# Reordered start-up of the mixer: weight and parameter loads, memory-norm squares, SSM rotation tables, and the first drive matmuls

A Trainium2 kernel in raw Bass, reviewed for correctness before it was run.

## The reference

~~~python
import math
import jax, jax.numpy as jnp
from jax import lax
import numpy as np
D_MODEL = 1024
BATCH = 1
SEQ = 256
DEPTH = 1
ATT_WIDTH = D_MODEL // 2
ATT_HEAD_DIM = 64
ATT_HEADS = ATT_WIDTH // ATT_HEAD_DIM
MOBA_BLOCK = 256
MOBA_TOPK = 3
MOBA_QCHUNK = 64
SSM_WIDTH = D_MODEL // 2
SSM_GROUP = 16
SSM_GROUPS = SSM_WIDTH // SSM_GROUP
SSM_STATE = 64
IN_WIDTH = 3 * ATT_WIDTH + SSM_WIDTH + 2 * D_MODEL
MEM_LEN = 256
XATTN_HEADS = 4
XATTN_HEAD_DIM = D_MODEL // 8
XATTN_WIDTH = XATTN_HEADS * XATTN_HEAD_DIM
N_EXPERTS = 32
EXPERT_TOPK = 4
D_FF = D_MODEL
SWIGLU_LIMIT = 7.0
SWIGLU_ALPHA = 1.702
MOE_BLOCK = 256
RMS_EPS = 1e-6
NEG_INF = -1e30
kernel_name = "hybrid_moba_s5_xattn_moe_layer"
def rmsnorm(x, g):
    xf = x.astype(jnp.float32)
    y = xf * lax.rsqrt(jnp.mean(xf * xf, axis=-1, keepdims=True) + RMS_EPS)
    return (y * g.astype(jnp.float32)).astype(x.dtype)
def moba_attention(q, k, v):
    B, H, S, Dh = q.shape
    nb = -(-S // MOBA_BLOCK)
    sp = nb * MOBA_BLOCK
    pad = ((0, 0), (0, 0), (0, sp - S), (0, 0))
    q, k, v = jnp.pad(q, pad), jnp.pad(k, pad), jnp.pad(v, pad)
    kb = k.reshape(B, H, nb, MOBA_BLOCK, Dh)
    vb = v.reshape(B, H, nb, MOBA_BLOCK, Dh)
    kmean = jnp.mean(kb.astype(jnp.float32), axis=3)
    topk = min(MOBA_TOPK, nb)
    nc = sp // MOBA_QCHUNK
    qc = q.reshape(B, H, nc, MOBA_QCHUNK, Dh).transpose(2, 0, 1, 3, 4)
    scale = Dh ** -0.5
    gather_blocks = jax.vmap(jax.vmap(lambda blocks, idx: blocks[idx]))
    def chunk(args):
        qi, ci = args
        qf = qi.astype(jnp.float32)
        start = ci * MOBA_QCHUNK
        own = start // MOBA_BLOCK
        qpos = start + jnp.arange(MOBA_QCHUNK)
        gate = jnp.einsum('bhqd,bhnd->bhqn', qf, kmean)
        gate = jnp.where(jnp.arange(nb) < own, gate, NEG_INF)
        _, sel = lax.top_k(gate, topk)
        valid = sel < own
        ks = gather_blocks(kb, sel)
        vs = gather_blocks(vb, sel)
        s_sel = jnp.einsum('bhqd,bhqkjd->bhqkj', qf, ks.astype(jnp.float32)) * scale
        s_sel = jnp.where(valid[..., None], s_sel, NEG_INF).reshape(B, H, MOBA_QCHUNK, topk * MOBA_BLOCK)
        k_own = lax.dynamic_index_in_dim(kb, own, axis=2, keepdims=False)
        v_own = lax.dynamic_index_in_dim(vb, own, axis=2, keepdims=False)
        s_own = jnp.einsum('bhqd,bhjd->bhqj', qf, k_own.astype(jnp.float32)) * scale
        kpos = own * MOBA_BLOCK + jnp.arange(MOBA_BLOCK)
        s_own = jnp.where(kpos[None, :] <= qpos[:, None], s_own, NEG_INF)
        p = jax.nn.softmax(jnp.concatenate([s_sel, s_own], axis=-1), axis=-1)
        p_sel = p[..., :topk * MOBA_BLOCK].reshape(B, H, MOBA_QCHUNK, topk, MOBA_BLOCK)
        p_own = p[..., topk * MOBA_BLOCK:]
        out = (jnp.einsum('bhqkj,bhqkjd->bhqd', p_sel, vs.astype(jnp.float32))
               + jnp.einsum('bhqj,bhjd->bhqd', p_own, v_own.astype(jnp.float32)))
        return out.astype(q.dtype)
    outs = lax.map(chunk, (qc, jnp.arange(nc)))
    return outs.transpose(1, 2, 0, 3, 4).reshape(B, H, sp, Dh)[:, :, :S]
def s5_ssm(u, a_re, a_im, log_dt, b_re, b_im, c_re, c_im, d_skip):
    B, S, G, C = u.shape
    uf = u.astype(jnp.float32)
    lam = lax.complex(jnp.minimum(a_re.astype(jnp.float32), -1e-4), a_im.astype(jnp.float32))
    dt = jnp.exp(log_dt.astype(jnp.float32))[:, None]
    lam_bar = jnp.exp(lam * dt)
    b_c = lax.complex(b_re.astype(jnp.float32), b_im.astype(jnp.float32))
    c_c = lax.complex(c_re.astype(jnp.float32), c_im.astype(jnp.float32))
    b_bar = ((lam_bar - 1.0) / lam)[..., None] * b_c
    bu = jnp.einsum('gpc,bsgc->sbgp', b_bar, uf.astype(jnp.complex64))
    a = jnp.broadcast_to(lam_bar[None, None], (S, 1, G, SSM_STATE))
    def combine(left, right):
        a1, b1 = left
        a2, b2 = right
        return a1 * a2, a2 * b1 + b2
    _, xs = lax.associative_scan(combine, (a, bu), axis=0)
    y = jnp.einsum('gcp,sbgp->bsgc', c_c, xs).real + d_skip.astype(jnp.float32) * uf
    return y.astype(u.dtype)
def hybrid_mixer(h, g, w_in, a_re, a_im, log_dt, b_re, b_im, c_re, c_im, d_skip,
                 w_glu, w_proj_a, w_out):
    B, S, _ = h.shape
    n = rmsnorm(h, g)
    z = n @ w_in
    splits = [ATT_WIDTH, 2 * ATT_WIDTH, 3 * ATT_WIDTH, 3 * ATT_WIDTH + SSM_WIDTH,
              3 * ATT_WIDTH + SSM_WIDTH + D_MODEL]
    q, k, v, u, ga, gb = jnp.split(z, splits, axis=-1)
    to_heads = lambda t: t.reshape(B, S, ATT_HEADS, ATT_HEAD_DIM).transpose(0, 2, 1, 3)
    ya = moba_attention(to_heads(q), to_heads(k), to_heads(v))
    ya = ya.transpose(0, 2, 1, 3).reshape(B, S, ATT_WIDTH) @ w_proj_a
    yb = s5_ssm(u.reshape(B, S, SSM_GROUPS, SSM_GROUP), a_re, a_im, log_dt,
                b_re, b_im, c_re, c_im, d_skip).reshape(B, S, SSM_WIDTH)
    zb = jax.nn.gelu(yb) @ w_glu
    yb = zb[..., :D_MODEL] * jax.nn.sigmoid(zb[..., D_MODEL:])
    merged = jax.nn.sigmoid(ga) * ya + jax.nn.sigmoid(gb) * yb
    return merged @ w_out
def cross_attention(h, mem, g, g_mem, w_xq, w_xkv, w_xo):
    B, S, _ = h.shape
    M = mem.shape[1]
    n = rmsnorm(h, g)
    mn = rmsnorm(mem, g_mem)
    q = (n @ w_xq).reshape(B, S, XATTN_HEADS, XATTN_HEAD_DIM)
    kv = mn @ w_xkv
    k = kv[..., :XATTN_WIDTH].reshape(B, M, XATTN_HEADS, XATTN_HEAD_DIM)
    v = kv[..., XATTN_WIDTH:].reshape(B, M, XATTN_HEADS, XATTN_HEAD_DIM)
    s = jnp.einsum('bshd,bmhd->bhsm', q, k).astype(jnp.float32) * (XATTN_HEAD_DIM ** -0.5)
    p = jax.nn.softmax(s, axis=-1).astype(v.dtype)
    o = jnp.einsum('bhsm,bmhd->bshd', p, v).reshape(B, S, XATTN_WIDTH)
    return o @ w_xo
def moe_ffn(x2, w_router, b_router, w_gu, b_gu, w_dn, b_dn):
    T, D = x2.shape
    logits = (x2 @ w_router + b_router).astype(jnp.float32)
    top_v, top_i = lax.top_k(logits, EXPERT_TOPK)
    gates = jax.nn.softmax(top_v, axis=-1)
    N = T * EXPERT_TOPK
    e_flat = top_i.reshape(N)
    order = jnp.argsort(e_flat)
    e_sorted = e_flat[order]
    tok_sorted = order // EXPERT_TOPK
    gate_sorted = gates.reshape(N)[order]
    counts = jnp.bincount(e_flat, length=N_EXPERTS)
    starts = jnp.cumsum(counts) - counts
    padded = ((counts + MOE_BLOCK - 1) // MOE_BLOCK) * MOE_BLOCK
    pends = jnp.cumsum(padded)
    pstarts = pends - padded
    dest = pstarts[e_sorted] + jnp.arange(N) - starts[e_sorted]
    nblk = -(-N // MOE_BLOCK) + N_EXPERTS
    buf = jnp.zeros((nblk * MOE_BLOCK, D), x2.dtype).at[dest].set(x2[tok_sorted])
    blk_expert = jnp.clip(jnp.searchsorted(pends, jnp.arange(nblk) * MOE_BLOCK, side='right'),
                          0, N_EXPERTS - 1)
    def expert_block(args):
        xb, e = args
        gu = xb @ w_gu[e] + b_gu[e]
        gate = jnp.minimum(gu[:, :D_FF], SWIGLU_LIMIT)
        up = jnp.clip(gu[:, D_FF:], -SWIGLU_LIMIT, SWIGLU_LIMIT)
        hid = (up + 1.0) * gate * jax.nn.sigmoid(SWIGLU_ALPHA * gate)
        return hid @ w_dn[e] + b_dn[e]
    out = lax.map(expert_block, (buf.reshape(nblk, MOE_BLOCK, D), blk_expert)).reshape(nblk * MOE_BLOCK, D)
    y = out[dest] * gate_sorted.astype(out.dtype)[:, None]
    return jax.ops.segment_sum(y, tok_sorted, num_segments=T)
def setup_inputs(seed: int = 0) -> dict:
    key = jax.random.key(seed)
    ks = jax.random.split(key, 32)
    L = DEPTH
    f32 = jnp.float32
    nrm = lambda k, shape, scale: jax.random.normal(k, shape, f32) * scale
    gain = lambda k, shape: 1.0 + 0.02 * jax.random.normal(k, shape, f32)
    return {
        "x": nrm(ks[0], (BATCH, SEQ, D_MODEL), 1.0),
        "mem": nrm(ks[1], (BATCH, MEM_LEN, D_MODEL), 1.0),
        "g_mix": gain(ks[2], (L, D_MODEL)),
        "w_in": nrm(ks[3], (L, D_MODEL, IN_WIDTH), D_MODEL ** -0.5),
        "a_re": -0.5 + nrm(ks[4], (L, SSM_GROUPS, SSM_STATE), 0.01),
        "a_im": math.pi * jnp.arange(SSM_STATE, dtype=f32)[None, None, :]
                + nrm(ks[5], (L, SSM_GROUPS, SSM_STATE), 0.01),
        "log_dt": jax.random.uniform(ks[6], (L, SSM_GROUPS), f32, math.log(1e-3), math.log(1e-1)),
        "b_re": nrm(ks[7], (L, SSM_GROUPS, SSM_STATE, SSM_GROUP), (2 * SSM_GROUP) ** -0.5),
        "b_im": nrm(ks[8], (L, SSM_GROUPS, SSM_STATE, SSM_GROUP), (2 * SSM_GROUP) ** -0.5),
        "c_re": nrm(ks[9], (L, SSM_GROUPS, SSM_GROUP, SSM_STATE), (2 * SSM_STATE) ** -0.5),
        "c_im": nrm(ks[10], (L, SSM_GROUPS, SSM_GROUP, SSM_STATE), (2 * SSM_STATE) ** -0.5),
        "d_skip": nrm(ks[11], (L, SSM_GROUPS, SSM_GROUP), 1.0),
        "w_glu": nrm(ks[12], (L, SSM_WIDTH, 2 * D_MODEL), SSM_WIDTH ** -0.5),
        "w_proj_a": nrm(ks[13], (L, ATT_WIDTH, D_MODEL), ATT_WIDTH ** -0.5),
        "w_out": nrm(ks[14], (L, D_MODEL, D_MODEL), D_MODEL ** -0.5),
        "g_xattn": gain(ks[15], (L, D_MODEL)),
        "g_mem": gain(ks[16], (L, D_MODEL)),
        "w_xq": nrm(ks[17], (L, D_MODEL, XATTN_WIDTH), D_MODEL ** -0.5),
        "w_xkv": nrm(ks[18], (L, D_MODEL, 2 * XATTN_WIDTH), D_MODEL ** -0.5),
        "w_xo": nrm(ks[19], (L, XATTN_WIDTH, D_MODEL), XATTN_WIDTH ** -0.5),
        "g_moe": gain(ks[20], (L, D_MODEL)),
        "w_router": nrm(ks[21], (L, D_MODEL, N_EXPERTS), D_MODEL ** -0.5),
        "b_router": nrm(ks[22], (L, N_EXPERTS), 0.01),
        "w_gu": nrm(ks[23], (L, N_EXPERTS, D_MODEL, 2 * D_FF), D_MODEL ** -0.5),
        "b_gu": nrm(ks[24], (L, N_EXPERTS, 2 * D_FF), 0.01),
        "w_dn": nrm(ks[25], (L, N_EXPERTS, D_FF, D_MODEL), D_FF ** -0.5),
        "b_dn": nrm(ks[26], (L, N_EXPERTS, D_MODEL), 0.01),
        "g_final": gain(ks[27], (D_MODEL,)),
    }
def reference(x, mem, g_mix, w_in, a_re, a_im, log_dt, b_re, b_im, c_re, c_im, d_skip,
              w_glu, w_proj_a, w_out, g_xattn, g_mem, w_xq, w_xkv, w_xo,
              g_moe, w_router, b_router, w_gu, b_gu, w_dn, b_dn, g_final):
    h = x
    for l in range(DEPTH):
        h = h + hybrid_mixer(h, g_mix[l], w_in[l], a_re[l], a_im[l], log_dt[l], b_re[l], b_im[l],
                             c_re[l], c_im[l], d_skip[l], w_glu[l], w_proj_a[l], w_out[l])
        h = h + cross_attention(h, mem, g_xattn[l], g_mem[l], w_xq[l], w_xkv[l], w_xo[l])
        n = rmsnorm(h, g_moe[l]).reshape(-1, D_MODEL)
        h = h + moe_ffn(n, w_router[l], b_router[l], w_gu[l], b_gu[l], w_dn[l], b_dn[l]).reshape(h.shape)
    return rmsnorm(h, g_final)
_drawn_inputs = setup_inputs
def setup_inputs(seed=0):
    import zlib
    import numpy as np
    out = dict(_drawn_inputs(seed))
    spreads = {}
    factors = {'g_mix': 2.851,
     'a_re': 64.0,
     'c_im': 4.448,
     'g_xattn': 8.0,
     'g_mem': 4.612,
     'b_gu': 44.001,
     'b_dn': 50.538,
     'g_final': 9.724,
     'g_moe': 5.639,
     'b_router': 8.0}
    for name, (base, spread) in spreads.items():
        noise = np.random.default_rng([zlib.crc32(name.encode()), seed]).standard_normal(out[name].shape)
        drawn = base * np.exp(spread * noise) if base else spread * noise
        out[name] = __import__('jax').numpy.asarray(drawn.astype(out[name].dtype))
    for name, factor in factors.items():
        out[name] = (out[name] * factor).astype(out[name].dtype)
    return out
~~~

## The kernel before

This version passed the check below.

Parts that the change does not touch are left out, as marked.

~~~python
from contextlib import ExitStack
import concourse.bass as bass
from concourse import mybir
F32 = mybir.dt.float32
BF16 = mybir.dt.bfloat16
I32 = mybir.dt.int32
U32 = mybir.dt.uint32
ALU = mybir.AluOpType
ACT = mybir.ActivationFunctionType
AX = mybir.AxisListType.X
P = 128
D = 1024
S = 256
TT = S // P
KD = D // P
HEADS, DH = 8, 64
XH, XDH = 4, 128
G, NS, GC = 32, 64, 16
PAIRS = G // 2
QG = 4
E, TOPK, FF = 32, 4, 1024
SLOTS = 64
ROUNDS = S // SLOTS
AHEAD = 16
HALF = 512
EPS = 1e-6
NEG = -1e30
LIMIT, ALPHA = 7.0, 1.702
ROUND = 12582912.0
TWO_PI = 6.2831850
OFF = 16384.0
FW = 6
SLOT = 2048
STEPS = PAIRS + 2
MM = 4
R_ARE, R_LDT, R_DSK, R_AIM, R_GAIN = 0, 32, 48, 64, 80
N_ROWS = R_GAIN + 4 * KD
# ... lines 38 to 55 left out
def units():
    def tiles(name, t):
        return [((name, t, kq), "dve") for kq in range(2)]
    out = tiles("nT", 0) + [(("rows",), "dve")] + tiles("nT", 1)
    out += [(("u", c), "act") for c in range(4)] + [(("q", c), "act") for c in range(4)]
    out += [(("Bd", 0), "dve"), (("Bd", 1), "dve"), (("C", 0), "dve"), (("C", 1), "dve")]
    out += [(("k", c), "act") for c in range(4)] + [(("v", hf, t), "act") for hf in range(2) for t in range(TT)]
    for j in range(STEPS):
# ... lines 64 to 88 left out
def build_layer(nc, x, mem, g_mix, w_in, a_re, a_im, log_dt, b_re, b_im, c_re, c_im, d_skip, w_glu, w_proj_a,
# ... lines 90 to 99 left out
    with ExitStack() as ctx:
        sem_names = {}
        def sem(name):
            sem_names[name] = ctx.enter_context(nc.semaphore(name))
# ... lines 104 to 107 left out
        arena = ctx.enter_context(nc.sbuf_tensor("arena", [P, total], F32))
# ... lines 109 to 135 left out
        a0 += 3072
        Bd = at(a0, 1024).rearrange("p (w q m) -> p w q m", w=2, q=QG)
        a0 += 1024
        assert a0 <= ring0 + 24576
# ... lines 140 to 151 left out
        xn_base = take(TT * D)
        xn = at(xn_base, TT * D).rearrange("p (t n) -> p t n", t=TT)
        xpT = at(xn_base, 2048).rearrange("p (b m s) -> p b m s", b=4, m=TT)
        nT_base = take(KD * S)
        nT = at(nT_base, KD * S).rearrange("p (k s) -> p k s", k=KD)
        attnT = at(take(4 * S), 4 * S).rearrange("p (c s) -> p c s", c=4)
        kx_base = take(4 * S)
# ... lines 159 to 162 left out
        mergedT = at(merged_base, KD * S).rearrange("p (k s) -> p k s", k=KD)
        junk = at(merged_base, TT * D).rearrange("p (t n) -> p t n", t=TT)
        n2T = at(merged_base, KD * S).rearrange("p (k s) -> p k s", k=KD)
        xp = at(merged_base, 2048).rearrange("p (b t s) -> p b t s", b=4, t=TT)
# ... lines 167 to 196 left out
        topi = ctx.enter_context(nc.sbuf_tensor("topi", [P, TT, 8], U32))
        topf = at(take(16), 16).rearrange("p (t e) -> p t e", t=TT)
        brt = at(take(E), E)
        rounds_i = ctx.enter_context(nc.sbuf_tensor("rounds_i", [P, 1], I32))
# ... lines 201 to 213 left out
        GT = moe(S)
# ... lines 215 to 220 left out
        psum = ctx.enter_context(nc.psum_tensor("psum", [P, 8, HALF], F32))
        BU, Y, DN = 4, 6, 7
        own_bank = {("logits", 0): BU, ("logits", 1): BU + 1, ("pos",): DN, ("GT",): BU}
        x_in = [sem(f"x_in{t}") for t in range(TT)]
        mem_in, rows_in, b_in, c_in = sem("mem_in"), sem("rows_in"), sem("b_in"), sem("c_in")
        w_in_s = [sem(f"weights_in{s}") for s in range(FW)]
        router_in, gfin_in = sem("router_in"), sem("gfin_in")
# ... lines 228 to 230 left out
        rows_used = sem("rows_used")
        mm = sem("mm")
        unit_read = {"dve": sem("dve_read"), "act": sem("act_read")}
        sq = sem("sq")
# ... lines 235 to 264 left out
        def ready(eng, u):
            eng.wait_ge(mm, number[u] + 1)
        def evacuated(eng, u):
            eng.wait_ge(unit_read[reader[u]], rank[u] + 1)
        def later_rounds(eng, body):
# ... lines 270 to 277 left out
                sp.wait_ge(gu_used, (i - 2) * KD + k + 1)
                sp.dma_start(gu_slots[b][k], w_gu[0].rearrange("e (k p) n -> (e k) p n", p=P)
                             [bass.ds(e * KD + k, 1)].rearrange("a p n -> p (a n)")).then_inc(gu_in[b][k], 16)
        def dn_loads(sp, i, e):
            for k in range(FF // P):
                sp.wait_ge(dn_used, (i - 1) * (FF // P) + k + 1)
                sp.dma_start(dn_ring[k], w_dn[0].rearrange("e (k p) n -> (e k) p n", p=P)
                             [bass.ds(e * (FF // P) + k, 1)].rearrange("a p n -> p (a n)")).then_inc(dn_in[k], 16)
        def rest_of_loads(sp, first):
            with sp.Fori(0, E // 2 - 1) as e2:
                for b in range(2):
                    e = e2 * 2 + b
                    gu_loads(sp, first + e + 2, e + 2, b)
                    dn_loads(sp, first + e + 1, e + 1)
            dn_loads(sp, first + E - 1, E - 1)
        @block.sync
        def _(sp):
            for t in range(TT):
                sp.dma_start(h[:, t, :], x[0, t * P:(t + 1) * P, :]).then_inc(x_in[t], 16)
            def load(n):
                name, cut, c = order[n]
                if n >= FW:
                    if last_user[n - FW] is None:
                        sp.wait_ge(rows_used, last_user[:n - FW + 1].count(None))
                    else:
                        ready(sp, last_user[n - FW])
                w, dst = weights[name], front[n % FW]
                if cut == "rows":
                    sp.dma_start(dst.rearrange("p (k n) -> p k n", k=2),
                                 w.rearrange("(k p) n -> p k n", p=P)[:, c:c + 2, :]).then_inc(w_in_s[n % FW], 16)
                else:
                    k = 8 if cut == "cols" else 4
                    sp.dma_start(dst.rearrange("p (k n) -> p k n", k=k),
                                 w.rearrange("(k p) n -> p k n", p=P)[:, :, c:c + SLOT // k]).then_inc(w_in_s[n % FW], 16)
            load(0)
            sp.wait_ge(cleared, 1)
            for r, src in ((R_ARE, a_re[0].rearrange("(j two) p -> j two p", two=2)),
                           (R_AIM, a_im[0].rearrange("(j two) p -> j two p", two=2))):
                sp.dma_start(rows[r:r + PAIRS, :].rearrange("j (two p) -> j two p", two=2), src).then_inc(rows_in, 16)
            sp.dma_start(ldt[R_LDT:R_LDT + PAIRS, :], log_dt[0].rearrange("(j two) -> j two", two=2)).then_inc(rows_in, 16)
            for i, g in enumerate((g_mix, g_xattn, g_mem, g_moe)):
                sp.dma_start(rows[R_GAIN + i * KD:R_GAIN + (i + 1) * KD, :], g[0].rearrange("(k p) -> k p", p=P)).then_inc(rows_in, 16)
            sp.dma_start(rows[R_DSK:R_DSK + QG, :].rearrange("q (g c) -> q g c", c=GC),
                          d_skip[0].rearrange("(q g) c -> q g c", q=QG)).then_inc(rows_in, 16)
            load(1)
            sp.wait_ge(cleared, 3)
            for w, b in enumerate((b_re, b_im)):
                for two in range(2):
                    sp.dma_start(b_raw[two * NS:(two + 1) * NS, w, :, two * GC:(two + 1) * GC],
                                 b[0].rearrange("(j two) p c -> two p j c", two=2)[two]).then_inc(b_in, 16)
            for w, c in enumerate((c_re, c_im)):
                for dup in range(2):
                    sp.dma_start(c_raw[:, w, :, dup * NS:(dup + 1) * NS],
                                 c[0].rearrange("(q g) c p -> (g c) q p", q=QG)).then_inc(c_in, 16)
            for n in range(2, FW):
                load(n)
            ready(sp, ("nT", 1, 1))
            for t in range(TT):
                sp.dma_start(xn[:, t, :], mem[0, t * P:(t + 1) * P, :]).then_inc(mem_in, 16)
            for n in range(FW, len(order)):
                load(n)
            sp.wait_ge(merged_s, KD)
            for part in range(3):
                sp.dma_start(bgu_raw[part * E:(part + 1) * E, :], b_gu[0]).then_inc(bgu_in, 16)
            for k in range(KD):
                sp.dma_start(gu_even[k], w_gu[0, 0, k * P:(k + 1) * P, :]).then_inc(gu_in[0][k], 16)
            for k in range(FF // P):
                sp.dma_start(dn_ring[k], w_dn[0, 0, k * P:(k + 1) * P, :]).then_inc(dn_in[k], 16)
            sp.dma_start(router, w_router[0].rearrange("(k p) e -> p k e", p=P)).then_inc(router_in, 16)
            sp.dma_start(bdn[0:E, :], b_dn[0]).then_inc(router_in, 16)
            sp.dma_start(brt[0:1, :], b_router).then_inc(router_in, 16)
            for k, place in enumerate(gu_odd):
                if k == 0:
                    ready(sp, ("xq", 3))
                elif k == 2:
                    sp.wait_ge(bgu_s, 1)
                elif k == 3:
                    ready(sp, ("xo", TT - 1, 1))
                elif k == 6:
# ... lines 357 to 374 left out
        def _(pool):
# ... lines 376 to 402 left out
            for j in range(PAIRS):
# ... lines 404 to 407 left out
                else:
                    evacuated(pool, ("C", 1))
                for w in range(2):
                    last = gp.tensor_tensor(prod[:, j % 4, w], state[:, j % 2],
# ... lines 412 to 418 left out
            pool.wait_ge(gu_used, KD + 1)
            pool.dma_start(gfin, g_final.partition_broadcast(P)).then_inc(gfin_in, 16)
            root(5)
        @block.scalar
        def _(act):
            sa = nc.scalar
            def squares(t, src, scratch):
                sa.activation(scratch, src, ACT.Square, accum_out=stat[:, t:t + 1]).then_inc(sq, 1)
            act.wait_ge(cleared, 2)
            sa.activation(stat[:, 42:43], stat[:, 43:44], ACT.Square)
            for t in range(TT):
                act.wait_ge(x_in[t], 16)
                squares(t, h[:, t, :], junk[:, t, :])
            def evacuate(u, dst, scale=1.0, func=ACT.Copy, part=slice(0, P)):
                ready(act, u)
                sa.activation(dst, psum[part, bank_of(u), 0:dst.free_size()], func, scale=scale).then_inc(unit_read["act"], 1)
            act.wait_ge(par_s, 1)
            sa.activation(par[:, 3], cols[:, R_LDT:R_LDT + 16], ACT.Tanh, scale=1.0 / 16).then_inc(apar_s, 1)
            act.wait_ge(par_s, 2)
            sa.activation(par[:, 5], par[:, 4], ACT.Tanh, scale=0.5).then_inc(apar_s, 1)
            act.wait_ge(par_s, 3)
            for w in range(2):
                last = sa.activation(par[:, 8 + w], par[:, 6 + w], ACT.Sin, scale=TWO_PI)
            sa.activation(par[:, 10], par[:, 13], ACT.Sin, scale=TWO_PI / 2).then_inc(apar_s, 1)
            def turn(g):
                act.wait_ge(ang_s, g + 1)
                t = turns[:, 4 * g:4 * g + 4].rearrange("p j c s -> p (j c s)")
                sa.activation(t, t, ACT.Sin, scale=TWO_PI).then_inc(turn_s, 1)
            for c in range(4):
                evacuate(("u", c), uT[:, c, :])
            for c in range(4):
                evacuate(("q", c), qT[:, c, :])
            for c in range(4):
                evacuate(("k", c), kT[:, c, :])
            for hf in range(2):
                for t in range(TT):
                    evacuate(("v", hf, t), v_sb[:, t, hf * 256:(hf + 1) * 256])
                turn(hf)
            act.wait_ge(mem_in, 32)
            for t in range(TT):
                squares(t, xn[:, t, :], junk[:, t, :])
            turn(2)
            turn(3)
            def exps(hd):
                act.wait_ge(smax_s, hd + 1)
                b = sc[:, hd % 2]
                sa.activation(b[:, 0:P], b[:, 0:P], ACT.Exp, bias=stat[:, 12:13] if hd % 2 == 0 else stat[:, 14:15],
                              accum_out=stat[:, 16 + 2 * (hd % 2):17 + 2 * (hd % 2)])
                sa.activation(b[:, P:384], b[:, P:384], ACT.Exp, bias=stat[:, 13:14] if hd % 2 == 0 else stat[:, 15:16],
                              accum_out=stat[:, 17 + 2 * (hd % 2):18 + 2 * (hd % 2)]).then_inc(exp_s, 1)
            def gelu_square(q):
                act.wait_ge(gl1, q + 1)
                sa.activation(gtmp, yskip, ACT.Square).then_inc(gl2, 1)
            def gelu_tanh(q):
                act.wait_ge(gl3, q + 1)
                sa.activation(gtmp, gtmp, ACT.Tanh, scale=0.7978845608028654).then_inc(gl2, 1)
            for j in range(STEPS):
                if j % 2 == 0 and j < PAIRS:
                    exps(j // 2)
                if j % 2 == 0 and j >= 2:
                    hd = j // 2 - 1
                    if hd:
                        ready(act, ("O", hd - 1))
                    evacuate(("T", hd), scT)
                if j % 2 == 1 and j >= 3:
                    hd = (j - 3) // 2
                    part = slice(DH * (hd % 2), DH * (hd % 2) + DH)
                    evacuate(("O", hd), attnT[part, hd // 2, :], part=part)
                if j < PAIRS:
                    evacuate(("z", j), gates[:, j, :], scale=0.5, func=ACT.Tanh)
                if j % 4 == 1 and 5 <= j < PAIRS:
                    gelu_square((j - 5) // 4)
                if j % 4 == 2 and 5 <= j < PAIRS:
                    gelu_tanh((j - 6) // 4)
            gelu_square(3)
            gelu_tanh(3)
# ... lines 495 to 498 left out
            for t in range(TT):
                evacuated(act, ("out", t, 1))
                squares(t, h[:, t, :], xn[:, t, :])
            for c in range(4):
                evacuate(("xk", c), kxT[:, c, :])
# ... lines 504 to 523 left out
            for t in range(TT):
                evacuated(act, ("xo", t, 1))
                squares(t, h[:, t, :], xn[:, t, :])
            for t in range(TT):
                act.wait_ge(rt1, t + 1)
# ... lines 529 to 570 left out
            for t in range(TT):
                act.wait_ge(acc_s, t + 1)
                squares(t, psum[:, 2 * t:2 * t + 2, :].rearrange("p b n -> p (b n)"), xn[:, t, :])
        @block.vector
        def _(dve):
# ... lines 576 to 581 left out
            def normalise(n, t, src):
                dve.wait_ge(rstd_s, 2 * n + t - 1)
                ve.tensor_scalar(xn[:, t, :], src[:, t, :], stat[:, 4 + t:5 + t], None, ALU.mult).then_inc(xn_s, 1)
            def transposed(name, g, t, dst):
                for kq in range(2):
# ... lines 587 to 601 left out
            fence()
            transposed("nT", 0, 0, nT)
            fence().then_inc(read, 1)
            are, dt, lre, frac = par[:, 0], par[:, 1], par[:, 4], par[:, 2]
            ve.tensor_scalar(are, cols[:, R_ARE:R_ARE + 16], -1e-4, None, ALU.min).then_inc(par_s, 1)
            transposed("nT", 0, 1, nT)
            dve.wait_ge(apar_s, 1)
            def one_over_ratio(dst, t, tmp):
# ... lines 610 to 689 left out
            fence()
            reduce(turn_b, turn_b, big)
            for c, add in ((0, 0.25), (1, 0.0)):
                reduce(turn_a[:, :, c, :], ta, big, add)
            fence()
            def angles(g):
                js = slice(4 * g, 4 * g + 4)
                four = turns[:, js].rearrange("p j c s -> p (j c s)")
                for c in range(2):
                    ve.tensor_tensor(turns[:, js, c, :].rearrange("p j (a b) -> p j a b", a=16),
                                     turn_a[:, js, c, :].unsqueeze(3).broadcast_to((P, 4, 16, 16)),
                                     turn_b[:, js, :].unsqueeze(2).broadcast_to((P, 4, 16, 16)), ALU.add)
                fence()
                ve.tensor_scalar(whole, four, ROUND, ROUND, ALU.add, ALU.subtract)
                fence()
                ve.tensor_tensor(four, four, whole, ALU.subtract).then_inc(ang_s, 1)
            angles(0)
            for w in range(2):
                u = ("Bd", w)
                ready(dve, u)
                ve.tensor_copy(Bd[:, w], psum[:, bank_of(u), :].rearrange("p (q m) -> p q m", q=QG)).then_inc(read, 1)
            for w in range(2):
                u = ("C", w)
                ready(dve, u)
                for two in range(2):
                    sl = slice(two * NS, (two + 1) * NS)
                    src = psum[sl, bank_of(u), :].rearrange("p (j m) -> p j m", j=PAIRS)[:, :, two * GC:(two + 1) * GC]
                    dst = Ct[sl, :, :, two * GC:(two + 1) * GC]
                    if w == 0:
                        ve.tensor_copy(dst[:, 0], src)
                        last = ve.tensor_scalar(dst[:, 1], src, -1.0, None, ALU.mult)
                    else:
                        last = ve.tensor_scalar(dst[:, 2], src, -1.0, None, ALU.mult)
                last.then_inc(read, 1)
            for g in range(1, 4):
                angles(g)
            for t in range(TT):
                mean_square(2, t)
            for t in range(TT):
                normalise(2, t, xn)
            def scan(j):
                bank = BU + j % 2
                dve.wait_ge(bu_s, j + 1)
                dve.wait_ge(turn_s, j // 4 + 1)
                bu = psum[:, bank, :].rearrange("p (c s) -> p c s", c=2)
                ve.tensor_tensor(m_cos, bu, turns[:, j, 0, :].unsqueeze(1).broadcast_to((P, 2, S)), ALU.mult)
                ve.tensor_tensor(m_sin, bu, turns[:, j, 1, :].unsqueeze(1).broadcast_to((P, 2, S)), ALU.mult).then_inc(bu_read, 1)
                fence()
                ve.tensor_tensor(drive[:, 0], m_cos[:, 0], m_sin[:, 1], ALU.add)
                ve.tensor_tensor(drive[:, 1], m_cos[:, 1], m_sin[:, 0], ALU.subtract)
                fence()
                if j >= 2:
                    dve.wait_ge(prod_s, j - 1)
                for c in range(2):
                    last = ve.tensor_tensor_scan(state[:, j % 2, c], decay[:, j:j + 1].broadcast_to((P, S)), drive[:, c],
                                                 0.0, ALU.mult, ALU.add)
                last.then_inc(state_s, 1)
            def softmax_head(hd):
                u = ("S", hd)
                ready(dve, u)
                b = sc[:, hd % 2]
                if hd >= 2:
                    dve.wait_ge(mm, number[("T", hd - 2)] + 1)
                ve.scalar_tensor_tensor(b, psum[:, bank_of(u), 0:384], DH ** -0.5, mask, ALU.mult, ALU.add).then_inc(read, 1)
                fence()
                o = 12 + 2 * (hd % 2)
                ve.reduce_max(stat[:, 8:9], b[:, 0:P], AX)
                ve.reduce_max(stat[:, 9:10], b[:, P:384], AX)
                fence()
                ve.tensor_scalar(stat[:, o:o + 2], stat[:, 8:10], -1.0, None, ALU.mult).then_inc(smax_s, 1)
            def normalise_head(hd):
                dve.wait_ge(exp_s, hd + 1)
                b = sc[:, hd % 2]
                o = 16 + 2 * (hd % 2)
                ve.reciprocal(stat[:, 10:12], stat[:, o:o + 2])
# ... lines 765 to 781 left out
            for j in range(STEPS):
# ... lines 783 to 795 left out
                if j == PAIRS:
                    for t in range(TT):
                        transposed("memT", 2, t, nT)
            for c in range(KD):
                if c == 4:
# ... lines 801 to 804 left out
                ready(dve, u)
                evacuated(dve, ("z", PAIRS - 1))
                ve.scalar_tensor_tensor(gates[:, c, :], gates[:, c, :], 1.0, psum[:, bank_of(u), 0:S],
                                        ALU.add, ALU.mult).then_inc(read, 1)
            for c in range(KD):
                u = ("zb", c)
                evacuated(dve, ("zg", c))
                fence()
                ve.scalar_tensor_tensor(yskip, sc[:, c % 2, 0:S], 1.0, psum[:, bank_of(u), 0:S],
# ... lines 814 to 839 left out
            for hd in range(XH):
                evacuated(dve, ("XS", hd))
                ve.reciprocal(xstat[:, 24 + 2 * hd:26 + 2 * hd], xstat[:, 16 + 2 * hd:18 + 2 * hd])
                fence()
# ... lines 844 to 856 left out
            last.then_inc(bgu_s, 1)
            residual_norm("xo", 4, ("n3T", 3, 0, nT))
            transposed("n3T", 3, 1, nT)
            for part in range(3):
                rs = slice(part * E, (part + 1) * E)
# ... lines 862 to 963 left out
        def _(pe):
            te = nc.tensor
            done_blocks = [0]
            def open_unit(u):
                if number[u] >= MM:
                    evacuated(pe, plan[number[u] - MM][0])
                return psum[:, bank_of(u), :]
            def transposes(name, n_norm, t):
                for kq in range(2):
                    ps = open_unit((name, t, kq))
                    pe.wait_ge(xn_s, 2 * n_norm + t - 1)
                    for k in range(4):
                        last = te.transpose(ps[:, k * P:(k + 1) * P], xn[:, t, (4 * kq + k) * P:(4 * kq + k + 1) * P], ident)
                    last.then_inc(mm, 1)
            def next_block():
                n = done_blocks[0]
                done_blocks[0] += 1
                arrived(pe, n)
                return front[n % FW]
            def column_unit(u, w, c, rhs, kn):
                ps = open_unit(u)
                for k in range(kn):
                    last = te.matmul(ps[:, 0:S], w[:, k, c * P:(c + 1) * P], rhs[:, k, :], start=(k == 0), stop=(k == kn - 1))
                last.then_inc(mm, 1)
            pe.wait_ge(consts, 1)
            transposes("nT", 1, 0)
            ps = open_unit(("rows",))
            pe.wait_ge(ldt_rows, 1)
            te.transpose(ps[:, 0:N_ROWS], rows[0:N_ROWS, :], ident[0:N_ROWS, 0:N_ROWS]).then_inc(mm, 1)
            transposes("nT", 1, 1)
            def parameters():
                for w in range(2):
                    ps = open_unit(("Bd", w))
                    pe.wait_ge(bbar_s, 1)
                    for q in range(QG):
                        last = te.transpose(ps[:, q * P:(q + 1) * P], b_bar[:, w, 4 * q:4 * q + 4, :].rearrange("p j c -> p (j c)"), ident)
                    last.then_inc(mm, 1)
                for w in range(2):
                    ps = open_unit(("C", w))
                    pe.wait_ge(c_in, 64)
                    for q in range(QG):
                        last = te.transpose(ps[:, q * P:(q + 1) * P], c_raw[:, w, q, :], ident)
                    last.then_inc(mm, 1)
            evacuated(pe, ("nT", 1, 1))
            for name in ("u", "q", "k"):
                for hf in range(2):
                    w = next_block().rearrange("p (k n) -> p k n", k=KD)
                    for c in range(2):
                        column_unit((name, 2 * hf + c), w, c, nT, KD)
                if name == "q":
                    parameters()
            for hf in range(2):
                w = next_block().rearrange("p (k n) -> p k n", k=KD)
                for t in range(TT):
                    u = ("v", hf, t)
                    ps = open_unit(u)
                    for k in range(KD):
                        last = te.matmul(ps[:, 0:256], nT[:, k, t * P:(t + 1) * P], w[:, k, :], start=(k == 0), stop=(k == KD - 1))
                    last.then_inc(mm, 1)
            evacuated(pe, ("Bd", 1))
            def drive_in(j):
                if j >= 2:
                    pe.wait_ge(bu_read, j - 1)
                if j % 4 == 0:
                    evacuated(pe, ("u", j // 4))
                o = 32 * (j % 4)
                for w in range(2):
                    last = te.matmul(psum[:, BU + j % 2, w * S:(w + 1) * S], Bd[o:o + 32, w, j // 4, :],
                                     uT[o:o + 32, j // 4, :], start=True, stop=True)
                last.then_inc(bu_s, 1)
            def y_out(q):
                pe.wait_ge(prod_s, 4 * (q + 1))
                if q == 0:
                    evacuated(pe, ("C", 1))
                else:
                    pe.wait_ge(gl1, q)
                for n, (w, m, c) in enumerate(((0, 0, 0), (2, 0, 1), (1, 1, 1), (2, 1, 0))):
                    for jj in range(4):
                        last = te.matmul(psum[32 * jj:32 * jj + 32, Y, 0:S], Ct[:, w, 4 * q + jj, :], prod[:, jj, m, c, :],
                                         start=(n == 0), stop=(n == 3))
                last.then_inc(y_s, 1)
            def scores(hd):
                ps = open_unit(("S", hd))
                o, c = DH * (hd % 2), hd // 2
                if hd % 2 == 0:
                    evacuated(pe, ("k", c))
                te.matmul(ps[:, 0:P], qT[o:o + DH, c, 0:P], kT[o:o + DH, c, 0:P], start=True, stop=True)
                te.matmul(ps[:, P:384], qT[o:o + DH, c, P:S], kT[o:o + DH, c, :], start=True, stop=True).then_inc(mm, 1)
            def probs_T(hd):
                ps = open_unit(("T", hd))
                pe.wait_ge(prob_s, hd + 1)
                b = sc[:, hd % 2]
                for n in range(3):
                    last = te.transpose(ps[:, n * P:(n + 1) * P], b[:, n * P:(n + 1) * P], ident)
                last.then_inc(mm, 1)
            def weighted(hd):
                open_unit(("O", hd))
                evacuated(pe, ("T", hd))
                evacuated(pe, ("v", 1, 1))
                o = DH * (hd % 2)
                ps = psum[o:o + DH, bank_of(("O", hd)), :]
                te.matmul(ps[:, 0:S], v_sb[:, 0, hd * DH:(hd + 1) * DH], scT[:, 0:S], start=True, stop=False)
                te.matmul(ps[:, P:S], v_sb[:, 1, hd * DH:(hd + 1) * DH], scT[:, S:384], start=False, stop=True).then_inc(mm, 1)
            for j in range(STEPS):
                if j < PAIRS:
                    drive_in(j)
                if j % 2 == 0 and j < PAIRS:
                    scores(j // 2)
                if j % 2 == 0 and j >= 2:
                    probs_T(j // 2 - 1)
                if j % 2 == 1 and j >= 3:
                    weighted((j - 3) // 2)
                if j < PAIRS:
                    if j % 2 == 0:
                        w = next_block().rearrange("p (k n) -> p k n", k=KD)
                    column_unit(("z", j), w, j % 2, nT, KD)
                if j == PAIRS:
                    for t in range(TT):
                        transposes("memT", 2, t)
                if j % 4 == 0 and 4 <= j < PAIRS:
                    y_out((j - 4) // 4)
            evacuated(pe, ("O", HEADS - 1))
            for hf in range(2):
                w = next_block().rearrange("p (k n) -> p k n", k=4)
                for c in range(4):
                    column_unit(("ya", 4 * hf + c), w, c, attnT, 4)
                if hf == 0:
                    y_out(3)
            pe.wait_ge(gelu_s, 4)
            for hf in range(2):
                wa = next_block().rearrange("p (k n) -> p k n", k=4)
                wb = next_block().rearrange("p (k n) -> p k n", k=4)
                for c in range(4):
                    column_unit(("zb", 4 * hf + c), wa, c, geluT, 4)
                    column_unit(("zg", 4 * hf + c), wb, c, geluT, 4)
            def rows_out(name, src, blocks, source_ready):
                ws = [next_block().rearrange("p (k n) -> p k n", k=2) for _ in range(blocks)]
                for t in range(TT):
                    for hf in range(2):
                        open_unit((name, t, hf))
                    for k in range(2 * blocks):
                        source_ready(k)
                        for hf in range(2):
# ... lines 1107 to 1109 left out
                            if k == 2 * blocks - 1:
                                last.then_inc(mm, 1)
                        if t == TT - 1 and k % 2 == 1 and k < 2 * blocks - 1:
                            last.then_inc(rows_used, 1)
            rows_out("out", mergedT, 4, lambda k: pe.wait_ge(merged_s, k + 1))
            transposes("n2T", 3, 0)
            for hf in range(2):
                w = next_block().rearrange("p (k n) -> p k n", k=KD)
                for c in range(2):
                    if hf == c == 0:
                        evacuated(pe, ("memT", 1, 1))
                    column_unit(("xk", 2 * hf + c), w, c, nT, KD)
            transposes("n2T", 3, 1)
            evacuated(pe, ("n2T", 1, 1))
            for hf in range(2):
                w = next_block().rearrange("p (k n) -> p k n", k=KD)
                for c in range(2):
                    column_unit(("xq", 2 * hf + c), w, c, n2T, KD)
            for hd in range(XH):
                ps = open_unit(("XS", hd))
                evacuated(pe, ("xq", hd))
                for t in range(TT):
                    last = te.matmul(ps[:, t * S:(t + 1) * S], attnT[:, hd, t * P:(t + 1) * P], kxT[:, hd, :], start=True, stop=True)
                last.then_inc(mm, 1)
            for hf in range(2):
                w = next_block().rearrange("p (k n) -> p k n", k=KD)
                for t in range(TT):
                    ps = open_unit(("xv", hf, t))
                    for k in range(KD):
                        last = te.matmul(ps[:, 0:256], nT[:, k, t * P:(t + 1) * P], w[:, k, :], start=(k == 0), stop=(k == KD - 1))
                    last.then_inc(mm, 1)
            def xprobs_T(hd):
                ps = open_unit(("XT", hd))
                pe.wait_ge(xprob_s, hd + 1)
                for m in range(TT):
                    for t in range(TT):
                        last = te.transpose(ps[:, m * S + t * P:m * S + (t + 1) * P], xp[:, hd, t, m * P:(m + 1) * P], ident)
                last.then_inc(mm, 1)
            xprobs_T(0)
            for hd in range(XH):
                if hd + 1 < XH:
                    xprobs_T(hd + 1)
                ps = open_unit(("XO", hd))
                evacuated(pe, ("XT", hd))
                for m in range(TT):
                    last = te.matmul(ps[:, 0:S], vx[:, m, hd * XDH:(hd + 1) * XDH], xpT[:, hd, m, :], start=(m == 0), stop=(m == 1))
                last.then_inc(mm, 1)
            rows_out("xo", attnT, 2, lambda k: evacuated(pe, ("XO", k)))
            for t in range(TT):
                transposes("n3T", 4, t)
                ps = open_unit(("logits", t))
                pe.wait_ge(router_in, 48)
                evacuated(pe, ("n3T", t, 1))
                for k in range(KD):
                    te.matmul(ps[:, 0:E], nT[:, k, t * P:(t + 1) * P], router[:, k, :], start=(k == 0), stop=False)
                te.matmul(ps[:, 0:E], ones[0:1, 0:P], brt[0:1, :], start=False, stop=True).then_inc(mm, 1)
            def open_sum(t):
                for hf in range(2):
                    last = te.matmul(psum[:, 2 * t + hf, :], ident, h[:, t, hf * HALF:(hf + 1) * HALF], start=True, stop=False)
                last.then_inc(opened, 1)
            open_sum(0)
            ps = open_unit(("pos",))
            pe.wait_ge(chosen_s, TT)
            te.matmul(ps[:, 0:E], tri, chosen[:, 0, :], start=True, stop=True)
            te.matmul(ps[:, E:2 * E], ones, chosen[:, 0, :], start=True, stop=False)
            te.matmul(ps[:, E:2 * E], tri, chosen[:, 1, :], start=False, stop=True)
            te.matmul(ps[:, 2 * E:3 * E], ones, chosen[:, 0, :], start=True, stop=False)
            te.matmul(ps[:, 2 * E:3 * E], ones, chosen[:, 1, :], start=False, stop=True).then_inc(mm, 1)
            ps = open_unit(("GT",))
            pe.wait_ge(rt1, TT + 1)
            for t in range(TT):
                last = te.transpose(ps[0:E, t * P:(t + 1) * P], gate_w[:, t, 0:E], ident)
            last.then_inc(mm, 1)
            open_sum(1)
            def gather(i, b):
                pe.wait_ge(pick_s, i + 1)
                for k in range(KD):
                    for t in range(TT):
                        last = te.matmul(psum[:, 6, k * SLOTS:(k + 1) * SLOTS], xn[:, t, k * P:(k + 1) * P], pick[b][:, t, :],
                                         start=(t == 0), stop=(t == TT - 1))
                last.then_inc(gather_s, 1)
# ... lines 1191 to 1293 left out
_INS = ["x", "mem", "g_mix", "w_in", "a_re", "a_im", "log_dt", "b_re", "b_im", "c_re", "c_im", "d_skip", "w_glu",
        "w_proj_a", "w_out", "g_xattn", "g_mem", "w_xq", "w_xkv", "w_xo", "g_moe", "w_router", "b_router", "w_gu",
        "b_gu", "w_dn", "b_dn", "g_final"]
def kernel(**inputs):
# ... lines 1298 to 1303 left out
    for name in _INS:
        a = _np.ascontiguousarray(inputs[name])
        arrays[f"in_{name}"] = a
        args.append(nc.dram_tensor(f"in_{name}", a.shape, _mybir.dt.from_np(a.dtype), kind="ExternalInput").ap())
    out = nc.dram_tensor("out_dram", (1, S, D), F32, kind="ExternalOutput").ap()
# ... lines 1309 to 1312 left out
~~~

## The change

The change shortens the path to the first SSM scan. The small parameter rows are loaded ahead of the first weight block. ScalarE takes the squares of `mem` and the first rotation table before it evacuates the V projection, and VectorE runs the memory norm before its last group of angles. TensorE issues the drive matmuls of pairs 0 and 1 before the V projection, so that both BU banks are full when the scans begin.

~~~diff
--- before.py
+++ after.py
@@ -308,9 +308,8 @@
                 else:
                     k = 8 if cut == "cols" else 4
                     sp.dma_start(dst.rearrange("p (k n) -> p k n", k=k),
                                  w.rearrange("(k p) n -> p k n", p=P)[:, :, c:c + SLOT // k]).then_inc(w_in_s[n % FW], 16)
-            load(0)
             sp.wait_ge(cleared, 1)
             for r, src in ((R_ARE, a_re[0].rearrange("(j two) p -> j two p", two=2)),
                            (R_AIM, a_im[0].rearrange("(j two) p -> j two p", two=2))):
                 sp.dma_start(rows[r:r + PAIRS, :].rearrange("j (two p) -> j two p", two=2), src).then_inc(rows_in, 16)
@@ -318,8 +317,9 @@
             for i, g in enumerate((g_mix, g_xattn, g_mem, g_moe)):
                 sp.dma_start(rows[R_GAIN + i * KD:R_GAIN + (i + 1) * KD, :], g[0].rearrange("(k p) -> k p", p=P)).then_inc(rows_in, 16)
             sp.dma_start(rows[R_DSK:R_DSK + QG, :].rearrange("q (g c) -> q g c", c=GC),
                           d_skip[0].rearrange("(q g) c -> q g c", q=QG)).then_inc(rows_in, 16)
+            load(0)
             load(1)
             sp.wait_ge(cleared, 3)
             for w, b in enumerate((b_re, b_im)):
                 for two in range(2):
@@ -449,16 +449,17 @@
             for c in range(4):
                 evacuate(("q", c), qT[:, c, :])
             for c in range(4):
                 evacuate(("k", c), kT[:, c, :])
+            act.wait_ge(mem_in, 32)
+            for t in range(TT):
+                squares(t, xn[:, t, :], junk[:, t, :])
+            turn(0)
             for hf in range(2):
                 for t in range(TT):
                     evacuate(("v", hf, t), v_sb[:, t, hf * 256:(hf + 1) * 256])
-                turn(hf)
-            act.wait_ge(mem_in, 32)
-            for t in range(TT):
-                squares(t, xn[:, t, :], junk[:, t, :])
-            turn(2)
+                turn(1 + hf)
+            turn(3)
             turn(3)
             def exps(hd):
                 act.wait_ge(smax_s, hd + 1)
                 b = sc[:, hd % 2]
@@ -720,14 +721,15 @@
                         last = ve.tensor_scalar(dst[:, 1], src, -1.0, None, ALU.mult)
                     else:
                         last = ve.tensor_scalar(dst[:, 2], src, -1.0, None, ALU.mult)
                 last.then_inc(read, 1)
-            for g in range(1, 4):
-                angles(g)
+            angles(1)
+            angles(2)
             for t in range(TT):
                 mean_square(2, t)
             for t in range(TT):
                 normalise(2, t, xn)
+            angles(3)
             def scan(j):
                 bank = BU + j % 2
                 dve.wait_ge(bu_s, j + 1)
                 dve.wait_ge(turn_s, j // 4 + 1)
@@ -1011,17 +1013,8 @@
                     for c in range(2):
                         column_unit((name, 2 * hf + c), w, c, nT, KD)
                 if name == "q":
                     parameters()
-            for hf in range(2):
-                w = next_block().rearrange("p (k n) -> p k n", k=KD)
-                for t in range(TT):
-                    u = ("v", hf, t)
-                    ps = open_unit(u)
-                    for k in range(KD):
-                        last = te.matmul(ps[:, 0:256], nT[:, k, t * P:(t + 1) * P], w[:, k, :], start=(k == 0), stop=(k == KD - 1))
-                    last.then_inc(mm, 1)
-            evacuated(pe, ("Bd", 1))
             def drive_in(j):
                 if j >= 2:
                     pe.wait_ge(bu_read, j - 1)
                 if j % 4 == 0:
@@ -1030,8 +1023,19 @@
                 for w in range(2):
                     last = te.matmul(psum[:, BU + j % 2, w * S:(w + 1) * S], Bd[o:o + 32, w, j // 4, :],
                                      uT[o:o + 32, j // 4, :], start=True, stop=True)
                 last.then_inc(bu_s, 1)
+            evacuated(pe, ("Bd", 1))
+            drive_in(0)
+            drive_in(1)
+            for hf in range(2):
+                w = next_block().rearrange("p (k n) -> p k n", k=KD)
+                for t in range(TT):
+                    u = ("v", hf, t)
+                    ps = open_unit(u)
+                    for k in range(KD):
+                        last = te.matmul(ps[:, 0:256], nT[:, k, t * P:(t + 1) * P], w[:, k, :], start=(k == 0), stop=(k == KD - 1))
+                    last.then_inc(mm, 1)
             def y_out(q):
                 pe.wait_ge(prod_s, 4 * (q + 1))
                 if q == 0:
                     evacuated(pe, ("C", 1))
@@ -1064,9 +1068,9 @@
                 ps = psum[o:o + DH, bank_of(("O", hd)), :]
                 te.matmul(ps[:, 0:S], v_sb[:, 0, hd * DH:(hd + 1) * DH], scT[:, 0:S], start=True, stop=False)
                 te.matmul(ps[:, P:S], v_sb[:, 1, hd * DH:(hd + 1) * DH], scT[:, S:384], start=False, stop=True).then_inc(mm, 1)
             for j in range(STEPS):
-                if j < PAIRS:
+                if 2 <= j < PAIRS:
                     drive_in(j)
                 if j % 2 == 0 and j < PAIRS:
                     scores(j // 2)
                 if j % 2 == 0 and j >= 2:
~~~

## The check

The check is the build for the chip, then a run in the instruction-level simulator with its race detector on. The run must end, and the outputs must be finite and agree with the reference within bounds. The ways it can end:

A. it passes
B. a data race: two accesses to the same memory (SBUF, PSUM or DRAM) that nothing orders, a PSUM bank conflict among them
C. a semaphore race: a wait that different increments can meet, or an increment or clear that is not ordered with a wait and can change what the wait sees
D. deadlock or hang: instructions wait on each other for ever, whether the build finds the cycle, the simulator stops, or the run times out
E. NaN or inf turns up in an output or on the way
F. wrong values: finite, but they differ from the reference by more than the check allows
G. a read of memory that was never written or still holds another tile's data, or an access out of bounds
H. the build refuses the kernel: no space, an operand or instruction that the hardware rules do not allow, or a check of the builder such as low-precision accumulation
I. the chip stops the program with an error

## The review, before the run

**Rotation tables (ScalarE), least trust.** `turn(g)` waits `ang_s >= g + 1`, applies `Sin` in place to `turns[:, 4g:4g+4]`, and increments `turn_s`.

- The old calls were `turn(0)`, `turn(1)` in the `hf` loop, then `turn(2)`, `turn(3)`.
- The new calls are `turn(0)`, then `turn(1 + hf)` giving 1 and 2. The diff then adds `turn(3)` above a `turn(3)` that stays as context.
- The sequence is therefore 0, 1, 2, 3, 3. Group 3 (pairs 12 to 15) goes through `Sin` twice, and `turn_s` ends at 5.

VectorE produces four increments of `ang_s`: `angles(0)`, `angles(1)`, `angles(2)`, `angles(3)`. The second `turn(3)` waits for 4, which the first had already waited for. Nothing makes it wait for the first call's completion: there is no wait on `turn_s` and no trip through another engine.

It then reads and rewrites the same `turns[:, 12:16]` bytes that the preceding ACTIVATE is writing. The Trainium skill's "VectorE: DVE Perf Modes" says that same-engine read-after-write is not safe without a semaphore, and gives a ScalarE case too.

The kernel keeps this rule elsewhere. `angles` puts `fence()` between `ve.tensor_scalar(whole, four, ...)` and `ve.tensor_tensor(four, four, whole, ...)`, although both are elementwise over the same pattern. `gtmp` on ScalarE goes through `gl2` and `gl3` between its square and its tanh. A race detector that demands those waits should flag the second `turn(3)`.

If it stayed silent, the values would still be wrong. The first pass leaves sin(2πf) in [-1, 1]. The second computes sin(6.283185·sin(2πf)), so cos and sin are corrupt for 4 of 16 pairs, which is 8 of 32 SSM groups. The argument also reaches ±6.28, while the normal input is reduced to ±π.

**VectorE readers of group 3.** `scan(12)` waits `turn_s >= 4`, which the first `turn(3)` satisfies. The second call precedes `exps(0)` on ScalarE. `normalise_head` waits on `exp_s`, which gives scans 12 to 15 an indirect order. The surest conflict is ScalarE against itself.

**Memory squares moved earlier.** `act.wait_ge(mem_in, 32)` covers both DMAs into `xn`. SP issues them after `ready(sp, ("nT", 1, 1))` and before any load that waits on a later unit, so there is no cycle. `junk` and `stat[:, 0:2]` were last used by the first norm, which is ordered through the u, q and k units. Safe.

**Memory norm before `angles(3)`.** `mean_square(2, t)` needs the ScalarE squares, which need only `mem_in` and the k evacuations. `normalise` then waits on `rstd_s`. Nothing visible in that chain depends on `angles(3)`. ScalarE's first `turn(3)` waits for it, and VectorE gets there. No deadlock found.

**Angle waits.** `turn(0)` needs `angles(0)`, which precedes the Bd copies. `turn(1)` and `turn(2)` need angles that follow the C copies. The k units already require those copies through `open_unit` with `MM = 4`. Safe.

**Early drives.** `drive_in(0)` and `drive_in(1)` write banks 4 and 5, not the four rotating banks. They follow `evacuated(pe, ("Bd", 1))`, and `drive_in(0)` waits for `("u", 0)`. The loop guard `2 <= j < PAIRS` keeps `bu_s` at 16 increments, and `drive_in(2)` waits `bu_read >= 1`. Safe.

**V projection.** The block order u, q, k, v and the unit order are unchanged, since drives consume neither blocks nor unit numbers. Safe.

**`load(0)` moved.** It has the same destination and semaphore and still precedes `load(1)`. Its wait on `cleared` does not depend on that weight block. Safe.

**Shapes, dtypes, space.** No new tile and no new operand form. The build should accept it.

Chances: A 2%, B 66%, C 3%, D 3%, E 2%, F 16%, G 1%, H 2%, I 5%.

Forecast: B.

## The result

The version failed with a data race.

~~~text
RaceCondition: Single-core race (core 0)
READ(arena) without proper synchronization with prior op WRITE(arena) which is Activation instruction #30, but this READ is only synchronized with Activation instructions through #22.
Prior Instruction I-1103 : ACT Activation wait:S[ang_s]>=4 out=[dt.float32@arena_set+6144:[[53184, 128], [1, 2048]]] in=[dt.float32@arena_set+6144:[[53184, 128], [1, 2048]], 0, 6.283185, 0] func=ActivationFunctionType.Sin  update:S[turn_s]++1
Current Instruction I-1105 : ACT Activation wait:S[ang_s]>=4 out=[dt.float32@arena_set+6144:[[53184, 128], [1, 2048]]] in=[dt.float32@arena_set+6144:[[53184, 128], [1, 2048]], 0, 6.283185, 0] func=ActivationFunctionType.Sin  update:S[turn_s]++1
~~~

## The repair

A later version passed the same check. Against the failing version:

~~~diff
--- before.py
+++ after.py
@@ -453,19 +453,18 @@
             act.wait_ge(mem_in, 32)
             for t in range(TT):
                 squares(t, xn[:, t, :], junk[:, t, :])
             turn(0)
             for hf in range(2):
                 for t in range(TT):
                     evacuate(("v", hf, t), v_sb[:, t, hf * 256:(hf + 1) * 256])
                 turn(1 + hf)
             turn(3)
-            turn(3)
             def exps(hd):
                 act.wait_ge(smax_s, hd + 1)
                 b = sc[:, hd % 2]
                 sa.activation(b[:, 0:P], b[:, 0:P], ACT.Exp, bias=stat[:, 12:13] if hd % 2 == 0 else stat[:, 14:15],
                               accum_out=stat[:, 16 + 2 * (hd % 2):17 + 2 * (hd % 2)])
                 sa.activation(b[:, P:384], b[:, P:384], ACT.Exp, bias=stat[:, 13:14] if hd % 2 == 0 else stat[:, 15:16],
                               accum_out=stat[:, 17 + 2 * (hd % 2):18 + 2 * (hd % 2)]).then_inc(exp_s, 1)
             def gelu_square(q):
                 act.wait_ge(gl1, q + 1)
~~~

## Why

**The fault.** The change puts `turn(1 + hf)` in the `hf` loop and turns the old `turn(2)` into `turn(3)`, while the old `turn(3)` stays below it. ScalarE therefore runs `turn` for groups 0, 1, 2, 3, 3.

`turn` reads and writes one slice in place: `sa.activation(t, t, ACT.Sin, scale=TWO_PI)`. For g = 3 that is pairs 12 to 15, which is 4 × 2 × 256 = 2048 elements per partition. Both instructions in the message have that count, the scale 6.283185 and `wait:S[ang_s]>=4`. Both also have the offset 6144, which is 3 × 2048.

The second call waits for the same value of `ang_s` as the first, so that wait learns nothing about the first call. The `then_inc(turn_s, 1)` of the first call is not waited on by ScalarE before the second.

**The numbers in the message.** ScalarE's program is printed whole up to this place, so its Activations can be counted from 1:

- the warm-up square is #1 and the two squares of `x` are #2 and #3;
- the five parameter activations are #4 to #8;
- the u, q and k evacuations are #9 to #20;
- the two squares of `mem` are #21 and #22;
- `turn(0)` is #23, two v evacuations #24 and #25, `turn(1)` #26, two more #27 and #28, and `turn(2)` #29;
- the first `turn(3)` is #30 and the second is #31.

The message names #30 as the prior write, which is the first `turn(3)`.

"Through #22" fits as well. On VectorE `angles(3)` now follows `mean_square(2, t)` and `normalise(2, t, xn)`. If `mean_square` waits on `sq`, the fourth `ang_s` increment proves that the second square of `mem`, #22, is complete. The body of `mean_square` is left out, so this link is inferred from the matching number.

The other path reaches less far. The last v unit was opened only after the unit four places earlier, `("k", 3)`, had been evacuated, and that is #20. Eight Activations, #23 to #30, are therefore unordered against #31. Only #30 touches the same bytes.

**The repair.** It deletes one of the two `turn(3)` lines and changes nothing else. The sequence becomes 0, 1, 2, 3, one call per `ang_s` increment.

This is a cure and not only a silencing of the check, because the second call was also wrong arithmetic. The first pass leaves sin(2πf) in the slice, and the second would compute sin(6.283185 · sin(2πf)). A semaphore between the two calls would have ordered them and kept the double sine in pairs 12 to 15, which are 8 of the 32 groups (not run).

The rest of the change survives unaltered in the version that passed: the moved `load(0)`, the earlier squares of `mem`, `angles(3)` after the norm, the early `drive_in(0)` and `drive_in(1)`, and the guard `2 <= j < PAIRS`. None of these is at fault.

**Not settled.** The run stopped at the race, so no output of the failing version was compared. How far the double sine would have moved the outputs past the bounds is not run.

## On a chip

Yes: by the code's arithmetic the chip would apply `Sin` twice to pairs 12 to 15 and corrupt those rotation tables, even with perfect ordering. Whether the missing wait would itself give stale reads is not settled: the Trainium skill's "VectorE: DVE Perf Modes" reports stale same-engine reads on ScalarE for an accumulator output used as the next op's `scale`, and on VectorE for the tail of a tile just written, but not for a long in-place ScalarE pass such as this one.

## The review in hindsight

The review was right in both cause and letter. The deciding step was to write out the calls after the diff, "0, 1, 2, 3, 3", counting the `turn(3)` that stays as a context line together with the one that is added.

The second step was to ask what the repeated call waits for. The review found that "The second `turn(3)` waits for 4, which the first had already waited for", with no wait on `turn_s` and no trip through another engine. That put the race ahead of wrong values, since the checker stops before any output is compared.

It also kept the second harm apart from the first by working out sin(6.283185·sin(2πf)). This shows that added ordering alone would be no repair. The places it closed as safe, among them the early drives, the `bu_s` count and the moved `load(0)`, are unchanged in the version that passed.

## What to carry to other kernels

When calls are moved or renumbered, write out the full sequence of arguments after the change, context lines included, and match it one for one with the producer's increments. When a repeated in-place call waits for a value that its twin has already met, that wait does not show that the twin has finished, even on one engine. Before adding a semaphore to clear such a report, check whether the second pass should exist at all.
